# A change to a kernel

A Trainium2 kernel in Tile for eight cores. Each change is traced through the code before it is run; then its result is given, and at the end why.

## The inputs

From the reference program:

~~~python
D_MODEL = 2048
BATCH = 1
SEQ = 256
DEPTH = 1
RMS_EPS = 1e-6
ATTN_HEADS = 16
ATTN_HEAD_DIM = 128
Q_LORA = 512
KV_LORA = 256
IDX_HEADS = 16
IDX_DIM = 64
INDEX_TOPK = 256
Q_BLOCK = 128
SSM_EXPAND = 2
SSM_INNER = SSM_EXPAND * D_MODEL
SSM_HEAD_DIM = 64
SSM_HEADS = SSM_INNER // SSM_HEAD_DIM
SSM_GROUPS = 8
SSM_HEADS_PER_GROUP = SSM_HEADS // SSM_GROUPS
SSM_STATE = 128
SSM_CONV = 4
SSM_CONV_DIM = SSM_INNER + 2 * SSM_GROUPS * SSM_STATE
SSM_CHUNK = 256
PEER_HEADS = 8
PEER_NKEYS = 128
PEER_EXPERTS = PEER_NKEYS * PEER_NKEYS
PEER_KEY_DIM = 128
PEER_TOPK = 16
PEER_BLOCK = 128
IN_WIDTHS = (Q_LORA, KV_LORA, IDX_DIM, IDX_HEADS, SSM_INNER, SSM_CONV_DIM, SSM_HEADS, D_MODEL, D_MODEL)
IN_WIDTH = sum(IN_WIDTHS)
IN_OFFSETS = tuple(int(o) for o in np.cumsum(IN_WIDTHS)[:-1])
kernel_name = "hybrid_dsa_mamba2_peer_block"
~~~

The reference program's inputs, by name, type and shape, before any split over the cores:

~~~text
x: bfloat16 [1, 256, 2048]
g_norm1: bfloat16 [1, 2048]
w_in: bfloat16 [1, 2048, 15248]
g_cq: bfloat16 [1, 512]
g_ckv: bfloat16 [1, 256]
w_uq: bfloat16 [1, 512, 2048]
w_ukv: bfloat16 [1, 256, 4096]
g_qn: bfloat16 [1, 128]
g_kn: bfloat16 [1, 128]
w_iq: bfloat16 [1, 512, 1024]
w_o_attn: bfloat16 [1, 2048, 2048]
conv_w: bfloat16 [1, 4, 6144]
conv_b: bfloat16 [1, 6144]
dt_bias: bfloat16 [1, 64]
a_log: bfloat16 [1, 64]
d_skip: bfloat16 [1, 64]
g_ssm: bfloat16 [1, 4096]
w_o_ssm: bfloat16 [1, 4096, 2048]
w_out: bfloat16 [1, 2048, 2048]
g_norm2: bfloat16 [1, 2048]
w_peer_q: bfloat16 [1, 2048, 2048]
peer_keys: bfloat16 [1, 8, 2, 128, 128]
peer_u: bfloat16 [1, 16384, 2048]
peer_v: bfloat16 [1, 16384, 2048]
~~~

## The kernel

This version passes the check below. Parts that the changes do not touch are left out, as marked.

~~~python
import ml_dtypes
import numpy as np
from concourse import bass, mybir
BF = mybir.dt.bfloat16
F32 = mybir.dt.float32
U32 = mybir.dt.uint32
ALU = mybir.AluOpType
ACT = mybir.ActivationFunctionType
AX = mybir.AxisListType
G8 = [list(range(8))]
EIGHT = ("core_a", "core_b", "hbm")
EPS = 1e-6
NEG = -1.0e30
SENT = -3.0e38
KB = 1024
# ... lines 16 to 24 left out
def _tables():
    selx = np.zeros((8, 128, 2, 4, 32), np.float32)
    nonc = np.zeros((8, 32, 256), np.float32)
    a16 = np.zeros((8, 128, 16), np.float32)
    for c in range(8):
        for tt in range(2):
# ... lines 31 to 33 left out
        a16[c] = 16 * c + np.arange(16)[None, :]
# ... lines 35 to 38 left out
    ident = np.eye(128, dtype=np.float32)
# ... lines 40 to 42 left out
    const = np.concatenate([ident, np.ones((128, 128), np.float32), fold, hm, iota], axis=1)
# ... lines 44 to 49 left out
    constb = np.concatenate([ident, 0.5 * ident, tri, tri, fold8, selrow.reshape(128, 1024)], axis=1)
    return per_core, np.ascontiguousarray(const), constb.astype(ml_dtypes.bfloat16)
def kernel(tc, ins, outs):
    nc = tc.nc
    V, S, P, T, SY = nc.vector, nc.scalar, nc.gpsimd, nc.tensor, nc.sync
    pid = nc.partition_id()
    per_core_np, const_np, constb_np = _tables()
    per_core_d = nc.inline_tensor(per_core_np, name="percore")
    const_d = nc.inline_tensor(const_np, name="constt")
    constb_d = nc.inline_tensor(constb_np, name="consttb")
    with tc.manual_schedule(engines={mybir.EngineType.PE, mybir.EngineType.DVE, mybir.EngineType.Activation, mybir.EngineType.Pool}), tc.sbuf_pool(name="small", bufs=1) as sm, tc.sbuf_pool(name="arena", bufs=1) as ar, \
            tc.psum_pool(name="pa", bufs=3) as ppa, tc.psum_pool(name="pf", bufs=5) as ppf:
        def at(shape, dtype, off, name, bufs=1):
            return ar.tile(shape, dtype, name=name, offset=off, bufs=bufs)
        def pa(shape, dtype=F32):
            return ppa.tile(shape, dtype, name="pa", tag="pa")
        def pf(shape, dtype=F32):
            return ppf.tile(shape, dtype, name="pf", tag="pf")
        def allgather(pairs, pattern="R p f -> S p R f", stream=None):
            with tc.collective(replica_groups=G8, shared_outs=[d for d, _ in pairs], sems=1, stream=stream) as cc:
                n = 0
                for d, s in pairs:
                    n += cc.remote_dma_broadcast_einops(d, s, remote_sem=cc.sems[0], repeat=pattern)
                cc.wait_inc(cc.sems[0], n, acquire=[d for d, _ in pairs])
                return cc.last_trigger
# ... lines 75 to 86 left out
        def ld(out, in_, depth=3, behind=None):
            i = SY.dma_start(out=out, in_=in_).ins
            if behind is not None:
                tc.add_manual_dep(i, behind.ins.name, SYNC, reason="behind a send")
            if chain:
                tc.add_manual_dep(i, chain[-1].name, ORDER, reason="load order")
            if len(chain) >= depth:
                tc.add_manual_dep(i, chain[-depth].name, SYNC, reason="load depth")
            chain.append(i)
            return i
        RA = Region(0, 64 * KB)
        RM = Region(152 * KB, 184 * KB)
        constb = sm.tile([128, constb_np.shape[1]], BF, name="constb")
        S.dma_start(out=constb[:, 0:256], in_=constb_d[:, 0:256])
        identb, identh = constb[:, 0:128], constb[:, 128:256]
# ... lines 102 to 105 left out
        x_d = ins["x"]
        w_in = ins["w_in"]
        for tt in range(2):
            ld(xt[tt][:], x_d[0, tt * 128:(tt + 1) * 128, :])
        vecs = sm.tile([46, 128], BF, name="vecs")
        S.dma_start(out=vecs[0:16, :], in_=ins["g_norm1"][0, :].rearrange("(k p) -> k p", p=128))
# ... lines 112 to 116 left out
        warm = sm.tile([128, 1], BF, name="warm")
        S.activation(warm[:], onesb[:], ACT.Square)
        mhalf = sm.tile([128, 8], F32, name="mhalf")
        V.memset(mhalf[:], -0.5)
# ... lines 121 to 127 stand in the diff
        hm = const[:, 288:292]
        iota = const[:, 292:420]
        cw, cb = ins["conv_w"], ins["conv_b"]
        P.dma_start(out=vecs[36:40, :], in_=cw[0, :, bass.ds(pid * 128 + 4096, 128)])
        P.dma_start(out=vecs[40:41, :], in_=cb[0:1, bass.ds(pid * 128 + 4096, 128)])
        P.dma_start(out=vecs[41:45, :], in_=cw[0, :, bass.ds(pid * 128 + 5120, 128)])
        P.dma_start(out=vecs[45:46, :], in_=cb[0:1, bass.ds(pid * 128 + 5120, 128)])
        for j in range(4):
            S.dma_start(out=vecs[16 + 4 * j:20 + 4 * j, :],
                        in_=cw[0, j, bass.ds(pid * 512, 512)].rearrange("(c p) -> c p", p=128))
# ... lines 138 to 143 stand in the diff
        SY.dma_start(out=hv[:, 0:1], in_=ins["dt_bias"][0, :].rearrange("(h o) -> h o", o=1))
# ... lines 145 to 153 stand in the diff
        V.memset(dch[:], 0.0)
        cins = [RM([128, 259], BF, f"cin{i}") for i in range(6)]
        for i in range(6):
            V.memset(cins[i][:, 0:3], 0.0)
        ths = [RM([128, 256], F32, f"th{i}") for i in range(2)]
        bct = RM([128, 2, 256], BF, "bct")
        xsT = RM([128, 4, 256], BF, "xsT")
        WG0 = RA.cur
        RA.cur += 18 * KB
        WG = Region(WG0, WG0 + 18 * KB)
# ... lines 164 to 166 left out
        cm = [RA([128, 106], F32, f"cm{tt}") for tt in range(2)]
        call = [RA([128, 848], F32, f"call{tt}") for tt in range(2)]
        wiq = RA([128, 4, 1024], BF, "wiq")
        rowv = RA([128, 512 + 256 + 128 + 128 + 512 + 8], BF, "rowv")
        wuq = RA([128, 4, 256], BF, "wuq")
# ... lines 172 to 183 stand in the diff
        xb = [pf([128, 4, 256], BF) for _ in range(4)]
        for tt in range(2):
# ... lines 186 to 191 stand in the diff
        def gmul(k):
            V.tensor_tensor(wgf[:, k], wc[:, k], g1T[:, k].unsqueeze(2).to_broadcast([128, 8, 106]), ALU.mult)
            S.copy(wgh[:, k], wgf[:, k])
        def hts(lo, hi):
            for k in range(lo, hi):
                V.tensor_scalar(hT[:, k, :], xT[:, k, :], g1T[:, k:k + 1], None, ALU.mult)
# ... lines 198 to 203 left out
        lat = [pa([128, 106]) for _ in range(2)]
# ... lines 205 to 218 left out
        def cdiags(*ii):
            for i in ii:
                for j in range(4):
                    S.activation(cdiag[:, i, j, :], identb, ACT.Identity, scale=vH[:, ccol(i, j):ccol(i, j) + 1])
# ... lines 223 to 225 left out
        rst = sm.tile([128, 2], F32, name="rst")
# ... lines 227 to 233 left out
        def bcast_mm(diag):
            b = pa([128, 256])
            for tt in range(2):
# ... lines 237 to 275 stand in the diff
                ld(wg[i][:, 8 * q:8 * q + 8, :],
                   w_in[0, 1024 * q:1024 * q + 1024, bass.ds(pid * 256 + 11152 + 2048 * i, 256)].rearrange("(k p) c -> p k c", p=128))
        nat = [120, 124, 88, 92, 96, 100, 12, 16, 20, 24, 104, 108, 112, 116, 144, 148]
        tra = [28] + nat[:15]
        uT, un = [None] * 16, [None] * 16
        def uload(j, behind=None):
            un[j] = at([128, 4, 512], BF, nat[j] * KB, f"un{j}")
            for g in range(4):
                ld(un[j][32 * g:32 * g + 32], ins["peer_u"][0, j * 128:(j + 1) * 128, 512 * g:512 * g + 512].rearrange("(m k) d -> k m d", k=32),
                   depth=8, behind=behind)
        def utrans(*jj):
            for j in jj:
                uT[j] = at([128, 8, 128, 2], BF, tra[j] * KB, f"uT{j}")
                src = un[j][:].rearrange("p m d -> p (m d)").bitcast(U32).rearrange("p (m h b i) -> p m b h i", m=4, h=2, b=8)
                dst = uT[j][:].rearrange("p b e z -> p (b e z)").bitcast(U32).rearrange("p (b m k) -> p m b k", b=8, m=4)
                for m in range(4):
                    V.transpose(dst[:, m], src[:, m])
# ... lines 293 to 297 left out
        def proj(i):
            b = pf([128, 256])
            for k in range(16):
                lw = wbc[i - 4][:, k, :] if i >= 4 else wxs[i // 2][:, k, (i % 2) * 128:(i % 2 + 1) * 128]
                T.matmul(b[:], lhsT=lw, rhs=hT[:, k, :], start=(k == 0), stop=(k == 15))
            return b
        def cin(i, b):
            V.tensor_tensor(cins[i][:, 3:259], b[:], rstb[:], ALU.mult)
        def conv(i):
            c = pf([128, 256])
            for j in range(4):
                T.matmul(c[:], lhsT=cdiag[:, i, j, :], rhs=cins[i][:, j:j + 256], start=(j == 0), stop=False)
            cc = ccol(i, 4)
            T.matmul(c[:], lhsT=vecs[:], rhs=identh[0:46, cc:cc + 1].to_broadcast([46, 256]), start=False, stop=True)
            S.activation(ths[i % 2 if i < 4 else 0][:], c[:], ACT.Tanh)
            return c
        def cout(i, c):
            V.scalar_tensor_tensor(bct[:, i - 4, :] if i >= 4 else xsT[:, i, :], ths[i % 2 if i < 4 else 0][:], 1.0, c[:], ALU.add, ALU.mult)
        p0 = proj(0)
        hvf = sm.tile([8, 4], F32, name="hvf")
# ... lines 318 to 326 left out
        rsc = sm.tile([128, 2, 2], F32, name="rsc")
        WG = Region(WG0, WG0 + 18 * KB)
        cqn = [WG([128, 512], F32, f"cqn{tt}") for tt in range(2)]
        cqs = [[WG([128, 512], BF, f"cqs{i}_{tt}") for tt in range(2)] for i in range(2)]
        ckn = [WG([128, 256], F32, f"ckn{tt}") for tt in range(2)]
# ... lines 332 to 335 left out
        for tt in range(2):
            S.activation(cj[:], call[tt][:, 0:512], ACT.Square, accum_out=ssc[:, 0, tt:tt + 1], scale=512.0 ** -0.5)
        for tt in range(2):
# ... lines 339 to 342 left out
        p1 = proj(1)
        kxp = pa([128, 256])
        for tt in range(2):
            T.transpose(kxp[:, tt * 128:(tt + 1) * 128], kx2[tt][:].rearrange("p a c -> p (a c)"), ident)
        wb = pa([128, 16])
        for tt in range(2):
            T.matmul(wb[:], lhsT=selx[:, tt, :], rhs=call[tt][:, 832:848], start=(tt == 0), stop=(tt == 1))
        for tt in range(2):
            S.activation(cj[:, 0:256], call[tt][:, 512:768], ACT.Square, accum_out=ssc[:, 1, tt:tt + 1], scale=256.0 ** -0.5)
        for tt in range(2):
            V.scalar_tensor_tensor(cqn[tt][:], call[tt][:, 0:512], rsc[:, 0, tt:tt + 1], rv["g_cq"], ALU.mult, ALU.mult)
# ... lines 354 to 356 left out
        for tt in range(2):
# ... lines 358 to 363 left out
                    T.matmul(sb[:, i, c, :], lhsT=cqs[i][tt][:, c * 128:(c + 1) * 128], rhs=selb[:, tt, :], start=(tt == 0), stop=(tt == 1))
        S.copy(kxT[0][:], kxp[:])
        V.tensor_tensor(kxT[1][:], kxp[:], kxT[0][:], ALU.subtract)
# ... lines 367 to 383 stand in the diff
            for i in range(2):
                for k in range(4):
                    T.matmul(qb[:, h, :], lhsT=wiq[:, k, h * 128:(h + 1) * 128], rhs=csT[i][:, k, :], start=(n == 0), stop=(n == 7))
# ... lines 387 to 398 stand in the diff
            z, g = i // 2, i % 2
            b = pa([128, 256])
            for n, (a, kk) in enumerate(((0, 0), (1, 0), (0, 1))):
                T.matmul(b[:], lhsT=qiT[a][64 * z:64 * z + 64, 4 * g:4 * g + 4, :].rearrange("p h q -> p (h q)"), rhs=kxT[kk][64 * z:64 * z + 64, :], start=(n == 0), stop=(n == 2))
# ... lines 403 to 421 stand in the diff
        def topk():
            for _ in range(8):
                V.max(m8[:], work[:])
                yield
                V.match_replace(work[:], m8[:], work[:], SENT)
                yield
        tk = topk()
        def step(n=1):
# ... lines 430 to 463 stand in the diff
            for i in range(2):
# ... lines 465 to 481 stand in the diff
        cbs = RM([128, 3, 128], BF, "cbs")
        S.copy(cbs[:], cbp[:])
        ex = sm.tile([128, 2, 8], F32, name="ex")
        V.tensor_tensor(ex[:, 0, :], c0b[:], dct[:, 0, 1, :], ALU.subtract)
# ... lines 486 to 538 stand in the diff
                for c in range(4):
                    T.transpose(b[:, i, c, :], cqs[i][tt][:, c * 128:(c + 1) * 128], identb)
            S.copy(cqT[0][:, :, tt * 128:(tt + 1) * 128], b[:, 0])
            V.tensor_copy(cqT[1][:, :, tt * 128:(tt + 1) * 128], b[:, 1])
        b = pa([128, 2, 256])
        for tt in range(2):
            for c in range(2):
# ... lines 546 to 552 stand in the diff
        vv = RA([128, 2, 2, 128], BF, "vv")
        rs8 = sm.tile([128, 2, 4], F32, name="rs8")
        def qkv(tt):
            qp = pa([128, 2, 128])
            n = 0
            for i in range(2):
# ... lines 559 to 565 stand in the diff
                    T.matmul(kp[:].rearrange("p j a d -> p (j a d)"), lhsT=ckT[i][:, k, tt * 128:(tt + 1) * 128], rhs=wukv[:, k, :], start=(n == 0), stop=(n == 3))
                    n += 1
            return qp, kp
        def qkss(tt, qp, kp):
            for j in range(2):
                S.activation(cj[:, 0:128], qp[:, j, :], ACT.Square, accum_out=ss8[:, tt, j:j + 1], scale=128.0 ** -0.5)
            for j in range(2):
                S.activation(cj[:, 0:128], kp[:, j, 0, :], ACT.Square, accum_out=ss8[:, tt, 2 + j:3 + j], scale=128.0 ** -0.5)
            S.copy(vv[:, tt], kp[:, :, 1, :])
            V.tensor_scalar(rs8[:, tt, :], ss8[:, tt, :], EPS, None, ALU.add)
            P.tensor_tensor(rs8[:, tt, :], rs8[:, tt, :], mhalf[:, 0:4], ALU.pow)
        def qknorm(tt, qp, kp):
            for j in range(2):
# ... lines 579 to 584 stand in the diff
        yj = RZ([128, 512], F32, "yj")
        msy = sm.tile([128, 2], F32, name="msy")
        rsy = sm.tile([128, 2], F32, name="rsy")
        RY = Region(cdiag0, cdiag0 + 6 * KB)
        ysT = [RY([128, 4, 128], BF, f"ysT{tt}") for tt in range(2)]
        yns = [RY([128, 512], BF, f"yn{tt}") for tt in range(2)]
        def yout(tt):
            yp = pf([128, 512])
            for h in range(8):
                T.matmul(yp[:, h * 64:(h + 1) * 64], lhsT=wd[tt][:, h, :], rhs=xdt[tt][:, h, :], start=(h == 0), stop=False)
            T.matmul(yp[:], lhsT=identb, rhs=xd[tt][:].rearrange("p h e -> p (h e)"), start=False, stop=True)
            return yp
        def ysq(tt):
            S.activation(yj[:], y2[tt][:], ACT.Square, accum_out=ssy[:, tt:tt + 1])
        def ypow(tt):
            V.tensor_scalar(msy[:, tt:tt + 1], ssy[:, tt:tt + 1], 1.0 / 512, EPS, ALU.mult, ALU.add)
            P.tensor_tensor(rsy[:, tt:tt + 1], msy[:, tt:tt + 1], mhalf[:, 0:1], ALU.pow)
        def ynorm(tt):
            V.scalar_tensor_tensor(yns[tt][:], y2[tt][:], rsy[:, tt:tt + 1], rv["g_ssm"], ALU.mult, ALU.mult)
        def ytrans(tt):
            b = pf([128, 4, 128], BF)
# ... lines 606 to 696 stand in the diff
            for j in range(2):
                for st in range(tt + 1):
                    T.transpose(tb[:, j, st, :], pb[tt][:, j, st * 128:(st + 1) * 128], identb)
            S.copy(pT[:, :, 0:tt + 1, :], tb[:, :, 0:tt + 1, :])
            return pT
        def attout2(tt, pT):
            ob = pa([128, 2, 128])
            for j in range(2):
# ... lines 705 to 717 stand in the diff
        for tt in range(2):
            xz = xown[:, tt, :].rearrange("p (c z) -> p z c", z=2)
            for z in range(2):
                T.transpose(xps[:, tt, z, :], xz[:, z, :], identb)
# ... lines 722 to 735 left out
        halves = [slice(128 * tt, 128 * tt + 128) for tt in range(2)]
        def oattn(tt):
            b = pf([128, 2, 128])
            for mc in range(2):
                for k in range(16):
# ... lines 741 to 747 stand in the diff
                for k in range(32):
# ... lines 749 to 754 stand in the diff
        sq = [RX([128, 2, 128], BF, f"sq{tt}") for tt in range(2)]
        s8 = [RS([8, 128], F32, f"s8_{tt}") for tt in range(2)]
        srow = [RS([1, 128], F32, f"srow{tt}") for tt in range(2)]
# ... lines 758 to 767 left out
        def wosum(tt):
            rb = pa([1, 128])
            for z in range(2):
                T.matmul(rb[:], lhsT=onesb[:], rhs=sq[tt][:, z, :], start=(z == 0), stop=(z == 1))
            S.copy(srow[tt][:], rb[:])
        with tc.collective(replica_groups=G8, shared_outs=[t[:] for t in mxall], sems=2, stream="x") as cc:
# ... lines 774 to 788 stand in the diff
                n = cc.remote_dma_broadcast_einops(xall[:, tt].rearrange("p b z t -> p b (z t)"), x1g[tt][:].rearrange("p z t -> p (z t)"), remote_sem=cc.sems[tt], repeat="R (b i) f -> S (R i) b f", sizes=dict(i=16))
                cc.wait_inc(cc.sems[tt], n, acquire=[xall[:, tt]])
# ... lines 791 to 800 stand in the diff
                cc.wait_inc(cc.sems[2 + tt], n, acquire=[s8[tt][:]])
        kb = pf([128, 2, 128], BF)
        for c in range(2):
            T.transpose(kb[:, c, :], keys[:, c, :], identb)
# ... lines 805 to 815 left out
        for tt in range(2):
# ... lines 817 to 822 left out
        for tt in range(2):
# ... lines 824 to 846 left out
        for tt in range(2):
# ... lines 848 to 941 left out
        def onehot_b(tt, gi):
            boh = at([128, 8, 128, 2], BF, 160 * KB + (gi % 2) * 4 * KB, f"boh{tt}_{gi}")
            V.tensor_tensor(boh[:], tvs(tt)[2][:, 8 * gi:8 * gi + 8, :].unsqueeze(2).to_broadcast([128, 8, 128, 2]),
                            iob[:].unsqueeze(1).to_broadcast([128, 8, 128, 2]), ALU.is_equal)
            return boh
# ... lines 947 to 1023 left out
        with tc.collective(replica_groups=G8, shared_outs=[t[:] for t in x1o], sems=1, stream="r") as cc:
            n = 0
            for tt in range(2):
                n += cc.remote_dma_broadcast_einops(x1o[tt][:], x1k[:, tt, :], remote_sem=cc.sems[0], rearrange="R (S p) f -> S p R f")
            cc.wait_inc(cc.sems[0], n, acquire=[t[:] for t in x1o])
# ... lines 1029 to 1035 left out
        def vchunk(i, q, mids=()):
# ... lines 1037 to 1046 left out
        def reduce(i):
            tt, d0, n = parts[i]
            for q in range(n):
                fb = pa([16, 512])
# ... lines 1051 to 1057 stand in the diff
                cc.wait_inc(cc.sems[i], n, acquire=[yrv[i][:]])
# ... lines 1059 to 1068 stand in the diff
            reduce(0)
            gat(0)
            vchunk(1, 1)
            a2a(1)
# ... lines 1073 to 1082 left out
        for i, (tt, d0, n) in enumerate(parts):
            SY.dma_start(out=out[0, tt * 128:(tt + 1) * 128, d0 * 512:(d0 + n) * 512], in_=fall[i][:])
~~~

## The check

Each version is built for the chip and then run in the instruction-level simulator with its race detector on. The run must end, and the outputs must be finite and agree with the reference within bounds. A version can fail by a data race, a semaphore race, a deadlock, NaN or inf, wrong values, a read of memory that it has not written, or a refusal by the build. The simulator fills memory that was never written with NaN and refuses most reads of bytes that still belong to an earlier tile. Tile gives a tile its slot at its first write; tiles of one tag take their slots in the order in which the code first writes them, while other ready work may be reordered; a deadlock over slots is found when the kernel is built.

## Change 1, to the kernel above

~~~diff
--- before.py
+++ after.py
@@ -121,7 +121,6 @@
         def wslice(off, per, n):
             return w_in[0, :, bass.ds(pid * per + off, n)].rearrange("(k p) c -> p k c", p=128)
         const = sm.tile([128, const_np.shape[1]], F32, name="const")
-        P.dma_start(out=const[:], in_=const_d[:])
         ident = const[:, 0:128]
         ones = const[:, 128:256]
         fold = const[:, 256:288]
@@ -138,6 +137,7 @@
         P.dma_start(out=vecs[32:36, :], in_=cb[0, bass.ds(pid * 512, 512)].rearrange("(c p) -> c p", p=128))
         g2b = sm.tile([128, 2], BF, name="g2b")
         P.dma_start(out=g2b[:], in_=ins["g_norm2"][0, :].rearrange("(p z) -> p z", z=2))
+        P.dma_start(out=const[:], in_=const_d[:])
         wdt = sm.tile([128, 16, 8], BF, name="wdt")
         ld(wdt[:], wslice(11088, 8, 8))
         hv = sm.tile([8, 2], BF, name="hv")
@@ -145,9 +145,7 @@
         SY.dma_start(out=hv[:, 1:2], in_=ins["a_log"][0, :].rearrange("(h o) -> h o", o=1))
         wxs = [at([128, 16, 256], BF, 64 * KB + i * 8 * KB, f"wxs{i}") for i in range(2)]
         ld(wxs[0][:], wslice(4944, 512, 256))
-        ld(constb[:, 256:1552], constb_d[:, 256:1552])
         wbc = [at([128, 16, 128], BF, (80 + 4 * i) * KB, f"wbc{i}") for i in range(2)]
-        ld(wbc[0][:], wslice(9040, 128, 128))
         cdiag0 = RM.cur
         cdiag = RM([128, 6, 4, 128], BF, "cdiag")
         dch = RM([128, 256], BF, "dch")
@@ -172,12 +170,21 @@
         wukv = RA([128, 2, 512], BF, "wukv")
         dcmo = RA.cur
         dcm = RA([8, 4, 256], F32, "dcm")
+        percore = sm.tile([128, per_core_np.shape[2]], F32, name="percore")
+        ld(percore[:], per_core_d[bass.ds(pid, 1), :, :].rearrange("a p f -> (a p) f"))
+        selx = percore[:, 0:256].rearrange("p (t m) -> p t m", t=2)
+        a16 = percore[:, 256:272]
+        nonc = percore[0:32, 272:528]
+        rv = {}
+        o = 0
+        for nm, n in (("g_cq", 512), ("g_ckv", 256), ("g_qn", 128), ("g_kn", 128), ("g_ssm", 512), ("d_skip", 8)):
+            ld(rowv[:, o:o + n], ins[nm][0:1, :].to_broadcast([128, n]), depth=4)
+            rv[nm] = rowv[:, o:o + n]
+            o += n
+        ld(wbc[0][:], wslice(9040, 128, 128))
         xT = at([128, 16, 256], BF, 136 * KB, "xT")
         hT = at([128, 16, 256], BF, 144 * KB, "hT")
         gps = pa([128, 16], BF)
-        T.transpose(gps[:], vecs[0:16, :], identb[0:16, 0:16])
-        g1T = sm.tile([128, 16], F32, name="g1T")
-        V.tensor_copy(g1T[:], gps[:])
         junk = at([128, 2048], BF, 88 * KB, "junk")
         junk2 = at([128, 2048], BF, 92 * KB, "junk2")
         ssq = sm.tile([128, 2], F32, name="ssq")
@@ -186,6 +193,9 @@
             for k in range(16):
                 T.transpose(xb[k // 4][:, k % 4, tt * 128:(tt + 1) * 128], xt[tt][:, k * 128:(k + 1) * 128], identb)
             if tt == 0:
+                T.transpose(gps[:], vecs[0:16, :], identb[0:16, 0:16])
+                g1T = sm.tile([128, 16], F32, name="g1T")
+                V.tensor_copy(g1T[:], gps[:])
                 S.activation(junk[:], xt[0][:], ACT.Square, accum_out=ssq[:, 0:1])
         for q in range(4):
             (S.copy if q % 2 == 0 else V.tensor_copy)(xT[:, 4 * q:4 * q + 4, :], xb[q][:])
@@ -237,39 +247,29 @@
                 T.matmul(b[:, tt * 128:(tt + 1) * 128], lhsT=ones, rhs=diag[:, tt, :], start=True, stop=True)
             return b
         dg = bcast_diag(rst)
-        hts(8, 13)
-        for tt in range(2):
-            V.tensor_scalar(cm[tt][:], lat[tt][:], rst[:, tt:tt + 1], None, ALU.mult)
-        sent = allgather([(call[tt][:].rearrange("p (r c) -> p r c", r=8), cm[tt][:]) for tt in range(2)])
+        hts(8, 10)
+        for tt in range(2):
+            gate_e1 = V.tensor_scalar(cm[tt][:], lat[tt][:], rst[:, tt:tt + 1], None, ALU.mult)
+        allgather([(call[tt][:].rearrange("p (r c) -> p r c", r=8), cm[tt][:]) for tt in range(2)])
         rbp = bcast_mm(dg)
         rstb = sm.tile([128, 256], F32, name="rstb")
-        hts(13, 16)
+        hts(10, 16)
         V.tensor_copy(rstb[:], rbp[:])
         rsth = sm.tile([128, 2], F32, name="rsth")
         V.tensor_scalar(rsth[:], rst[:], 0.5, None, ALU.mult)
-        percore = sm.tile([128, per_core_np.shape[2]], F32, name="percore")
-        ld(percore[:], per_core_d[bass.ds(pid, 1), :, :].rearrange("a p f -> (a p) f"), behind=sent)
-        selx = percore[:, 0:256].rearrange("p (t m) -> p t m", t=2)
-        a16 = percore[:, 256:272]
-        nonc = percore[0:32, 272:528]
-        rv = {}
-        o = 0
-        for nm, n in (("g_cq", 512), ("g_ckv", 256), ("g_qn", 128), ("g_kn", 128), ("g_ssm", 512), ("d_skip", 8)):
-            ld(rowv[:, o:o + n], ins[nm][0:1, :].to_broadcast([128, n]), depth=4)
-            rv[nm] = rowv[:, o:o + n]
-            o += n
         for q in range(2):
-            ld(wiq[:, 2 * q:2 * q + 2, :], ins["w_iq"][0, 256 * q:256 * q + 256, :].rearrange("(k p) c -> p k c", p=128))
+            ld(wiq[:, 2 * q:2 * q + 2, :], ins["w_iq"][0, 256 * q:256 * q + 256, :].rearrange("(k p) c -> p k c", p=128), behind=gate_e1 if q == 0 else None)
+        ld(constb[:, 256:1552], constb_d[:, 256:1552])
         ld(wbc[1][:], wslice(9040 + 1024, 128, 128))
         ld(wxs[1][:], wslice(4944 + 256, 512, 256))
+        ld(wuq[:], ins["w_uq"][0].rearrange("(k p) c -> p k c", p=128))
+        ld(wukv[:], ins["w_ukv"][0].rearrange("(k p) c -> p k c", p=128))
+        xown = RM([128, 2, 256], BF, "xown")
+        ld(xown[:], x_d[0, :, bass.ds(pid * 256, 256)].rearrange("(t p) c -> p t c", p=128))
         wz = at([128, 16, 512], BF, 88 * KB, "wz")
         for i in range(4):
             ld(wz[:, 4 * i:4 * i + 4, :],
                w_in[0, 512 * i:512 * i + 512, bass.ds(pid * 512 + 848, 512)].rearrange("(k p) c -> p k c", p=128))
-        ld(wuq[:], ins["w_uq"][0].rearrange("(k p) c -> p k c", p=128))
-        ld(wukv[:], ins["w_ukv"][0].rearrange("(k p) c -> p k c", p=128))
-        xown = RM([128, 2, 256], BF, "xown")
-        ld(xown[:], x_d[0, :, bass.ds(pid * 256, 256)].rearrange("(t p) c -> p t c", p=128))
         wg = [at([128, 16, 256], BF, (104 + 8 * i) * KB, f"wgate{i}") for i in range(2)]
         for i in range(2):
             for q in range(2):
@@ -367,17 +367,17 @@
         csT = [RA([128, 4, 32], BF, f"csT{i}") for i in range(2)]
         S.copy(csT[0][:], sb[:, 0])
         V.tensor_copy(csT[1][:], sb[:, 1])
-        cin(1, p1)
-        c0 = conv(0)
         S.activation(dcm[:, 2, :], dcm[:, 1, :], ACT.Abs, bias=hvf[:, 0:1])
         S.activation(dcm[:, 2, :], dcm[:, 2, :], ACT.Exp, scale=-1.0)
+        S.activation(dcm[:, 2, :], dcm[:, 2, :], ACT.Ln, bias=1.0)
+        cin(1, p1)
+        V.tensor_scalar(dcm[:, 3, :], dcm[:, 1, :], hvf[:, 0:1], 0.0, ALU.add, ALU.max)
         cin(4, p4)
         wm = sm.tile([128, 2, 2, 4], F32, name="wm")
         for z in range(2):
             V.tensor_tensor(wm[:, z], wb[:].rearrange("p (g a z) -> p z g a", g=2, a=4)[:, z], hm.unsqueeze(1).to_broadcast([128, 2, 4]), ALU.mult)
         w4 = sm.tile([128, 4], F32, name="w4")
         V.tensor_reduce(w4[:], wm[:].rearrange("p z g a -> p (z g) a"), AX.X, ALU.add)
-        cout(0, c0)
         qb = pa([128, 8, 32])
         for h in range(8):
             n = 0
@@ -387,12 +387,13 @@
                     n += 1
         V.tensor_scalar(rsc[:, 1], ssc[:, 1], EPS, None, ALU.add)
         P.tensor_tensor(rsc[:, 1], rsc[:, 1], mhalf[:, 0:2], ALU.pow)
-        V.tensor_scalar(dcm[:, 3, :], dcm[:, 1, :], hvf[:, 0:1], 0.0, ALU.add, ALU.max)
+        V.tensor_tensor(dcm[:, 0, :], dcm[:, 2, :], dcm[:, 3, :], ALU.add)
+        V.tensor_scalar(dcm[:, 2, :], dcm[:, 0, :], hvf[:, 2:3], -1.0, ALU.mult, ALU.mult)
+        V.memset(dcm[:, 3, :], 1.0)
         qiT = [RA([128, 8, 32], BF, f"qiT{i}") for i in range(2)]
         S.copy(qiT[0][:], qb[:])
         V.tensor_tensor(qiT[1][:], qb[:], qiT[0][:], ALU.subtract)
-        S.activation(dcm[:, 2, :], dcm[:, 2, :], ACT.Ln, bias=1.0)
-        cdiags(2, 3)
+        c0 = conv(0)
         rls = [RA([128, 256], F32, f"rl{i}") for i in range(2)]
         scp = pa([32, 256])
         def ilogits(i):
@@ -403,19 +404,32 @@
             V.tensor_scalar(rls[i % 2][:], b[:], 0.0, w4[:, i:i + 1], ALU.max, ALU.mult)
         def ifold(i):
             T.matmul(scp[:], lhsT=fold, rhs=rls[i % 2][:], start=(i == 0), stop=(i == 3))
+        V.tensor_tensor_scan(dcm[:, 1, :], dcm[:, 3, :], dcm[:, 2, :], 0.0, ALU.mult, ALU.add)
         ilogits(0)
         ilogits(1)
-        p5 = proj(5)
+        c1 = conv(1)
+        V.tensor_copy(dch[0:8, :], dcm[:, 1, :])
         ifold(0)
         ilogits(2)
+        V.tensor_tensor(dcm[:, 2, :], dcm[:, 1, :], dch[0:8, :], ALU.subtract)
         ifold(1)
         ilogits(3)
-        V.tensor_tensor(dcm[:, 0, :], dcm[:, 2, :], dcm[:, 3, :], ALU.add)
-        V.tensor_scalar(dcm[:, 2, :], dcm[:, 0, :], hvf[:, 2:3], -1.0, ALU.mult, ALU.mult)
-        cin(5, p5)
-        c4 = conv(4)
+        cout(0, c0)
+        V.tensor_copy(dch[32:40, :], dcm[:, 2, :])
+        dps = pf([128, 2, 2, 8])
+        for tt in range(2):
+            for w in range(2):
+                T.transpose(dps[:, tt, w, :], dcm[:, w, tt * 128:(tt + 1) * 128], ident[0:8, 0:8])
+        p5 = proj(5)
         ifold(2)
         ifold(3)
+        cout(1, c1)
+        V.tensor_tensor(dch[64:72, :], dcm[:, 2, :], dch[32:40, :], ALU.subtract)
+        dct = sm.tile([128, 2, 2, 8], F32, name="dct")
+        V.tensor_copy(dct[:], dps[:])
+        c4 = conv(4)
+        cin(5, p5)
+        cdiags(2, 3)
         work = RA([32, 256], F32, "work")
         V.scalar_tensor_tensor(work[:], nonc, NEG, scp[:], ALU.mult, ALU.add)
         m8 = sm.tile([32, 8], F32, name="m8")
@@ -430,34 +444,11 @@
             for _ in range(n):
                 next(tk, None)
         step()
-        V.memset(dcm[:, 3, :], 1.0)
-        step()
-        V.tensor_tensor_scan(dcm[:, 1, :], dcm[:, 3, :], dcm[:, 2, :], 0.0, ALU.mult, ALU.add)
-        step()
-        V.tensor_copy(dch[0:8, :], dcm[:, 1, :])
-        c1 = conv(1)
         cout(4, c4)
         step()
-        V.tensor_tensor(dcm[:, 2, :], dcm[:, 1, :], dch[0:8, :], ALU.subtract)
         c5 = conv(5)
-        step()
-        V.tensor_copy(dch[32:40, :], dcm[:, 2, :])
-        cout(1, c1)
-        step()
-        V.tensor_tensor(dch[64:72, :], dcm[:, 2, :], dch[32:40, :], ALU.subtract)
-        cout(5, c5)
-        p2 = proj(2)
-        dps = pf([128, 2, 2, 8])
-        for tt in range(2):
-            for w in range(2):
-                T.transpose(dps[:, tt, w, :], dcm[:, w, tt * 128:(tt + 1) * 128], ident[0:8, 0:8])
-        dct = sm.tile([128, 2, 2, 8], F32, name="dct")
-        step()
-        V.tensor_copy(dct[:], dps[:])
         c0b = sm.tile([128, 8], F32, name="c0b")
         dif = at([128, 2, 8, 128], F32, 128 * KB, "dif")
-        step()
-        cin(2, p2)
         dec = at([128, 2, 8, 128], BF, 136 * KB, "dec")
         for hp in range(4):
             b = pf([128, 2, 256])
@@ -465,17 +456,17 @@
                 T.matmul(b[:, i, :], lhsT=selrow[0:72, 2 * hp + i, :], rhs=dch[0:72, :], start=True, stop=False)
                 T.matmul(b[:, i, :], lhsT=identb, rhs=tri2, start=False, stop=True)
             if hp == 1:
-                p3 = proj(3)
+                p2 = proj(2)
             V.tensor_copy(c0b[:, 2 * hp:2 * hp + 2], b[:, :, 127])
             V.tensor_tensor(dif[:, :, 2 * hp:2 * hp + 2, :].rearrange("p t h u -> p h t u"), b[:].rearrange("p h (t u) -> p h t u", t=2),
                             dct[:, :, 1, 2 * hp:2 * hp + 2].rearrange("p t h -> p h t").unsqueeze(3).to_broadcast([128, 2, 2, 128]), ALU.subtract)
             step()
             S.activation(dec[:, :, 2 * hp:2 * hp + 2, :], dif[:, :, 2 * hp:2 * hp + 2, :], ACT.Exp)
+            if hp == 0:
+                cout(5, c5)
             if hp == 2:
-                cin(3, p3)
-                step()
-        c2 = conv(2)
-        c3 = conv(3)
+                cin(2, p2)
+        p3 = proj(3)
         cbp = pf([128, 3, 128])
         for i, (s, t) in enumerate(((0, 0), (1, 1), (0, 1))):
             T.matmul(cbp[:, i, :], lhsT=bct[:, 0, s * 128:(s + 1) * 128], rhs=bct[:, 1, t * 128:(t + 1) * 128], start=True, stop=True)
@@ -486,53 +477,12 @@
         V.tensor_tensor(ex[:, 1, :], dct[:, 1, 1, :], c0b[:], ALU.subtract)
         S.activation(ex[:], ex[:], ACT.Exp)
         step()
-        cout(2, c2)
+        for tt in range(2):
+            V.scalar_tensor_tensor(ckn[tt][:], call[tt][:, 512:768], rsc[:, 1, tt:tt + 1], rv["g_ckv"], ALU.mult, ALU.mult)
+        c2 = conv(2)
         step()
-        cout(3, c3)
-        V.tensor_tensor(ex[:, 0, :], ex[:, 0, :], dct[:, 0, 0, :], ALU.mult)
-        wd = [RM([128, 8, 128], BF, f"wd{tt}") for tt in range(2)]
-        for tt in range(2):
-            V.tensor_tensor(wd[tt][:], dec[:, tt], cbs[:, tt:tt + 1, :].to_broadcast([128, 8, 128]), ALU.mult)
-            step()
-        step(16)
-        m01 = RA([32, 256], BF, "m01")
-        V.scalar_tensor_tensor(m01[:], work[:], -2.0e38, nonc, ALU.is_ge, ALU.max)
-        mall = sm.tile([128, 2, 256], BF, name="mall")
-        allgather([(mall[:, tt, :], m01[16 * tt:16 * tt + 16, :]) for tt in range(2)], "R p f -> S (R p) f")
-        wos = at([128, 32, 256], BF, 64 * KB, "wos")
-        for q in range(4):
-            ld(wos[:, 8 * q:8 * q + 8, :], ins["w_o_ssm"][0, 1024 * q:1024 * q + 1024, :].rearrange("(k p) c -> p k c", p=128))
-        for j in range(2, 6):
-            uload(j)
-        zth = RM([128, 512], F32, "zth")
-        z2 = [RM([128, 512], F32, f"z2_{tt}") for tt in range(2)]
-        def zproj(tt):
-            zp = pf([128, 512])
-            for k in range(16):
-                T.matmul(zp[:], lhsT=hT[:, k, tt * 128:(tt + 1) * 128], rhs=wz[:, k, :], start=(k == 0), stop=(k == 15))
-            return zp
-        def zgate(tt, zp):
-            S.activation(zth[:], zp[:], ACT.Tanh, scale=rsth[:, tt:tt + 1])
-            V.scalar_tensor_tensor(z2[tt][:], zth[:], 1.0, zp[:], ALU.add, ALU.mult)
-        zp0 = zproj(0)
-        xtok = [RM([128, 8, 64], BF, f"xtok{st}") for st in range(2)]
-        xdt = [at([128, 8, 64], BF, (140 + st) * KB, f"xdt{st}") for st in range(3)]
-        xd = [RM([128, 8, 64], BF, f"xd{st}") for st in range(2)]
-        for st in range(2):
-            xp = pf([128, 512], BF)
-            for c in range(4):
-                T.transpose(xp[:, c * 128:(c + 1) * 128], xsT[:, c, st * 128:(st + 1) * 128], identb)
-            S.copy(xtok[st][:].rearrange("p h e -> p (h e)"), xp[:])
-        for tt in range(2):
-            V.scalar_tensor_tensor(ckn[tt][:], call[tt][:, 512:768], rsc[:, 1, tt:tt + 1], rv["g_ckv"], ALU.mult, ALU.mult)
-        for st in range(2):
-            V.tensor_tensor(xdt[st][:], xtok[st][:], dct[:, st, 0, :].unsqueeze(2).to_broadcast([128, 8, 64]), ALU.mult)
-            P.tensor_tensor(xd[st][:], xtok[st][:], rv["d_skip"].unsqueeze(2).to_broadcast([128, 8, 64]), ALU.mult)
-        zgate(0, zp0)
-        V.tensor_tensor(xdt[2][:], xtok[0][:], ex[:, 0, :].unsqueeze(2).to_broadcast([128, 8, 64]), ALU.mult)
-        gq = sm.tile([128, 128], F32, name="gq")
-        V.tensor_scalar(gq[:], rv["g_qn"], 128.0 ** -0.5, None, ALU.mult)
-        zp1 = zproj(1)
+        cin(3, p3)
+        step()
         for tt in range(2):
             b = pa([128, 2, 4, 128], BF)
             for i in range(2):
@@ -546,7 +496,15 @@
                 T.transpose(b[:, c, tt * 128:(tt + 1) * 128], ckn[tt][:, c * 128:(c + 1) * 128], ident)
         S.copy(ckT[0][:], b[:])
         V.tensor_tensor(ckT[1][:], b[:], ckT[0][:], ALU.subtract)
-        zgate(1, zp1)
+        step()
+        cout(2, c2)
+        step()
+        c3 = conv(3)
+        gq = sm.tile([128, 128], F32, name="gq")
+        V.tensor_scalar(gq[:], rv["g_qn"], 128.0 ** -0.5, None, ALU.mult)
+        V.tensor_tensor(ex[:, 0, :], ex[:, 0, :], dct[:, 0, 0, :], ALU.mult)
+        step()
+        cout(3, c3)
         ss8 = sm.tile([128, 2, 4], F32, name="ss8")
         qkn0 = RA.cur
         qkn = [RA([128, 4, 128], F32, f"qkn{tt}") for tt in range(2)]
@@ -559,7 +517,7 @@
                 for k in range(4):
                     T.matmul(qp[:].rearrange("p j d -> p (j d)"), lhsT=cqT[i][:, k, tt * 128:(tt + 1) * 128], rhs=wuq[:, k, :], start=(n == 0), stop=(n == 7))
                     n += 1
-            kp = pa([128, 2, 2, 128])
+            kp = pf([128, 2, 2, 128])
             n = 0
             for i in range(2):
                 for k in range(2):
@@ -579,6 +537,52 @@
                 V.scalar_tensor_tensor(qkn[tt][:, j, :], qp[:, j, :], rs8[:, tt, j:j + 1], gq[:], ALU.mult, ALU.mult)
             for j in range(2):
                 V.scalar_tensor_tensor(qkn[tt][:, 2 + j, :], kp[:, j, 0, :], rs8[:, tt, 2 + j:3 + j], rv["g_kn"], ALU.mult, ALU.mult)
+        qk0 = qkv(0)
+        step()
+        wd = [RM([128, 8, 128], BF, f"wd{tt}") for tt in range(2)]
+        V.tensor_tensor(wd[0][:], dec[:, 0], cbs[:, 0:1, :].to_broadcast([128, 8, 128]), ALU.mult)
+        step()
+        qk1 = qkv(1)
+        V.tensor_tensor(wd[1][:], dec[:, 1], cbs[:, 1:2, :].to_broadcast([128, 8, 128]), ALU.mult)
+        step()
+        qkss(0, *qk0)
+        step(16)
+        m01 = RA([32, 256], BF, "m01")
+        V.scalar_tensor_tensor(m01[:], work[:], -2.0e38, nonc, ALU.is_ge, ALU.max)
+        mall = sm.tile([128, 2, 256], BF, name="mall")
+        allgather([(mall[:, tt, :], m01[16 * tt:16 * tt + 16, :]) for tt in range(2)], "R p f -> S (R p) f")
+        qknorm(0, *qk0)
+        wos = at([128, 32, 256], BF, 64 * KB, "wos")
+        for q in range(4):
+            ld(wos[:, 8 * q:8 * q + 8, :], ins["w_o_ssm"][0, 1024 * q:1024 * q + 1024, :].rearrange("(k p) c -> p k c", p=128))
+        zth = RM([128, 512], F32, "zth")
+        z2 = [RM([128, 512], F32, f"z2_{tt}") for tt in range(2)]
+        def zproj(tt):
+            zp = pf([128, 512])
+            for k in range(16):
+                T.matmul(zp[:], lhsT=hT[:, k, tt * 128:(tt + 1) * 128], rhs=wz[:, k, :], start=(k == 0), stop=(k == 15))
+            return zp
+        def zgate(tt, zp):
+            S.activation(zth[:], zp[:], ACT.Tanh, scale=rsth[:, tt:tt + 1])
+            V.scalar_tensor_tensor(z2[tt][:], zth[:], 1.0, zp[:], ALU.add, ALU.mult)
+        thg = at([128, 4, 256], F32, 60 * KB, "thg")
+        def gate(i):
+            b = pf([128, 256])
+            for k in range(16):
+                T.matmul(b[:], lhsT=wg[i // 2][:, k, (i % 2) * 128:(i % 2 + 1) * 128], rhs=hT[:, k, :], start=(k == 0), stop=(k == 15))
+            return b
+        def gtanh(i, b):
+            V.tensor_tensor(thg[:, i, :], b[:], rstb[:], ALU.mult)
+            S.activation(thg[:, i, :], thg[:, i, :], ACT.Tanh, scale=0.5)
+        qkT = [RA([128, 4, 256], BF, f"qkT{i}") for i in range(2)]
+        assert RA.cur <= 60 * KB, RA.cur / KB
+        def qkt(w):
+            b = pa([128, 2, 256])
+            for j in range(2):
+                for tt in range(2):
+                    T.transpose(b[:, j, tt * 128:(tt + 1) * 128], qkn[tt][:, 2 * w + j, :], ident)
+            S.copy(qkT[0][:, 2 * w:2 * w + 2, :], b[:])
+            V.tensor_tensor(qkT[1][:, 2 * w:2 * w + 2, :], b[:], qkT[0][:, 2 * w:2 * w + 2, :], ALU.subtract)
         ssy = sm.tile([128, 2], F32, name="ssy")
         RZ = Region(128 * KB, 136 * KB)
         y2 = [RZ([128, 512], F32, f"y2_{tt}") for tt in range(2)]
@@ -606,91 +610,10 @@
             for c in range(4):
                 T.transpose(b[:, c, :], yns[tt][:, c * 128:(c + 1) * 128], identb)
             S.copy(ysT[tt][:], b[:])
-        qk0 = qkv(0)
-        yp0 = yout(0)
-        qkss(0, *qk0)
-        V.scalar_tensor_tensor(y2[0][:], z2[0][:], rsth[:, 0:1], yp0[:], ALU.mult, ALU.mult)
-        ysq(0)
-        qk1 = qkv(1)
-        for j in range(6, 10):
-            uload(j)
-        keys = sm.tile([128, 2, 128], BF, name="keys")
-        ld(keys[:], ins["peer_keys"][0, 0].rearrange("c k d -> k c d"))
-        ypow(0)
-        yp1 = yout(1)
-        op = pf([128, 8, 64])
-        T.matmul(op[:].rearrange("p h e -> p (h e)"), lhsT=cbs[:, 2, :], rhs=xdt[2][:].rearrange("p h e -> p (h e)"), start=True, stop=True)
-        qknorm(0, *qk0)
-        ynorm(0)
-        qkss(1, *qk1)
-        yo = at([128, 8, 64], F32, dcmo, "yo")
-        yof = yo[:].rearrange("p h e -> p (h e)")
-        V.tensor_tensor(yo[:], op[:], ex[:, 1, :].unsqueeze(2).to_broadcast([128, 8, 64]), ALU.mult)
-        V.tensor_tensor(yof, yof, yp1[:], ALU.add)
-        qknorm(1, *qk1)
-        V.scalar_tensor_tensor(y2[1][:], z2[1][:], rsth[:, 1:2], yof, ALU.mult, ALU.mult)
-        ysq(1)
-        ypow(1)
-        thg = at([128, 4, 256], F32, 60 * KB, "thg")
-        def gate(i):
-            b = pf([128, 256])
-            for k in range(16):
-                T.matmul(b[:], lhsT=wg[i // 2][:, k, (i % 2) * 128:(i % 2 + 1) * 128], rhs=hT[:, k, :], start=(k == 0), stop=(k == 15))
-            return b
-        def gtanh(i, b):
-            V.tensor_tensor(thg[:, i, :], b[:], rstb[:], ALU.mult)
-            S.activation(thg[:, i, :], thg[:, i, :], ACT.Tanh, scale=0.5)
-        qkT = [RA([128, 4, 256], BF, f"qkT{i}") for i in range(2)]
-        assert RA.cur <= 60 * KB, RA.cur / KB
-        def qkt(w):
-            b = pa([128, 2, 256])
-            for j in range(2):
-                for tt in range(2):
-                    T.transpose(b[:, j, tt * 128:(tt + 1) * 128], qkn[tt][:, 2 * w + j, :], ident)
-            S.copy(qkT[0][:, 2 * w:2 * w + 2, :], b[:])
-            V.tensor_tensor(qkT[1][:, 2 * w:2 * w + 2, :], b[:], qkT[0][:, 2 * w:2 * w + 2, :], ALU.subtract)
-        sall = at([128, 8, 2, 4, 128], BF, 128 * KB, "sall")
-        with tc.collective(replica_groups=G8, shared_outs=[sall[:, :, tt] for tt in range(2)], sems=2, stream="m") as cc:
-            def e3(tt):
-                n = cc.remote_dma_broadcast_einops(sall[:, :, tt].rearrange("p r c t -> p r (c t)"), ysT[tt][:].rearrange("p c t -> p (c t)"),
-                                                   remote_sem=cc.sems[tt], repeat="R p f -> S p R f")
-                cc.wait_inc(cc.sems[tt], n, acquire=[sall[:, :, tt]])
-            g0 = gate(0)
-            ytrans(0)
-            e3(0)
-            ynorm(1)
-            gtanh(0, g0)
-            qkt(0)
-            qkt(1)
-            g1 = gate(1)
-            ytrans(1)
-            e3(1)
-            sent = cc.last_trigger
-        gtanh(1, g1)
         atT = sm.tile([128, 2, 256], BF, name="atT")
-        lgb = []
-        for tt in range(2):
-            sl = 128 * (tt + 1)
-            b = pa([128, 2, 256])
-            for j in range(2):
-                for n, (a, kk) in enumerate(((0, 0), (1, 0), (0, 1))):
-                    T.matmul(b[:, j, 0:sl], lhsT=qkT[a][:, j, tt * 128:(tt + 1) * 128], rhs=qkT[kk][:, 2 + j, 0:sl], start=(n == 0), stop=(n == 2))
-            lgb.append(b)
         lg = [at([128, 2, 256], F32, qkn0 + tt * 2 * KB, f"lg{tt}") for tt in range(2)]
         pb = [at([128, 2, 256], BF, WG0 + (10 + tt) * KB, f"pb{tt}") for tt in range(2)]
         mx = [sm.tile([128, 3, 2], F32, name=f"mx{tt}") for tt in range(2)]
-        for tt in range(2):
-            sl = 128 * (tt + 1)
-            V.scalar_tensor_tensor(lg[tt][:, :, 0:sl], mall[:, tt:tt + 1, 0:sl].to_broadcast([128, 2, sl]), NEG, lgb[tt][:, :, 0:sl], ALU.mult, ALU.add)
-            V.tensor_reduce(mx[tt][:, 0, :], lg[tt][:, :, 0:sl], AX.X, ALU.max, negate=True)
-            for j in range(2):
-                S.activation(lg[tt][:, j, 0:sl], lg[tt][:, j, 0:sl], ACT.Exp, bias=mx[tt][:, 0, j:j + 1], accum_out=mx[tt][:, 1, j:j + 1])
-        for tt in range(2):
-            sl = 128 * (tt + 1)
-            V.reciprocal(mx[tt][:, 2, :], mx[tt][:, 1, :])
-            for j in range(2):
-                V.tensor_scalar(pb[tt][:, j, 0:sl], lg[tt][:, j, 0:sl], mx[tt][:, 2, j:j + 1], None, ALU.mult)
-        g2_ = gate(2)
         def attout(tt):
             pT = at([128, 2, 2, 128], BF, WG0 + (8 + tt) * KB, f"pT{tt}")
             tb = pa([128, 2, 2, 128], BF)
@@ -705,13 +628,87 @@
                 for st in range(tt + 1):
                     T.matmul(ob[:, j, :], lhsT=vv[:, st, j, :], rhs=pT[:, j, st, :], start=(st == 0), stop=(st == tt))
             V.tensor_copy(atT[:, :, tt * 128:(tt + 1) * 128], ob[:])
+        zp0 = zproj(0)
+        qkss(1, *qk1)
+        xtok = [RM([128, 8, 64], BF, f"xtok{st}") for st in range(2)]
+        xdt = [at([128, 8, 64], BF, (140 + st) * KB, f"xdt{st}") for st in range(3)]
+        xd = [RM([128, 8, 64], BF, f"xd{st}") for st in range(2)]
+        for st in range(2):
+            xp = pf([128, 512], BF)
+            for c in range(4):
+                T.transpose(xp[:, c * 128:(c + 1) * 128], xsT[:, c, st * 128:(st + 1) * 128], identb)
+            S.copy(xtok[st][:].rearrange("p h e -> p (h e)"), xp[:])
+        qkt(0)
+        qknorm(1, *qk1)
+        for st in range(2):
+            V.tensor_tensor(xdt[st][:], xtok[st][:], dct[:, st, 0, :].unsqueeze(2).to_broadcast([128, 8, 64]), ALU.mult)
+            P.tensor_tensor(xd[st][:], xtok[st][:], rv["d_skip"].unsqueeze(2).to_broadcast([128, 8, 64]), ALU.mult)
+        V.tensor_tensor(xdt[2][:], xtok[0][:], ex[:, 0, :].unsqueeze(2).to_broadcast([128, 8, 64]), ALU.mult)
+        zp1 = zproj(1)
+        for j in range(2, 10):
+            uload(j)
+        keys = sm.tile([128, 2, 128], BF, name="keys")
+        ld(keys[:], ins["peer_keys"][0, 0].rearrange("c k d -> k c d"))
+        qkt(1)
+        zgate(0, zp0)
+        yp0 = yout(0)
+        lgb = []
+        for tt in range(2):
+            sl = 128 * (tt + 1)
+            b = pa([128, 2, 256])
+            for j in range(2):
+                for n, (a, kk) in enumerate(((0, 0), (1, 0), (0, 1))):
+                    T.matmul(b[:, j, 0:sl], lhsT=qkT[a][:, j, tt * 128:(tt + 1) * 128], rhs=qkT[kk][:, 2 + j, 0:sl], start=(n == 0), stop=(n == 2))
+            lgb.append(b)
+        zgate(1, zp1)
+        V.scalar_tensor_tensor(y2[0][:], z2[0][:], rsth[:, 0:1], yp0[:], ALU.mult, ALU.mult)
+        ysq(0)
+        yp1 = yout(1)
+        op = pf([128, 8, 64])
+        T.matmul(op[:].rearrange("p h e -> p (h e)"), lhsT=cbs[:, 2, :], rhs=xdt[2][:].rearrange("p h e -> p (h e)"), start=True, stop=True)
+        g0 = gate(0)
+        for tt in range(2):
+            sl = 128 * (tt + 1)
+            V.scalar_tensor_tensor(lg[tt][:, :, 0:sl], mall[:, tt:tt + 1, 0:sl].to_broadcast([128, 2, sl]), NEG, lgb[tt][:, :, 0:sl], ALU.mult, ALU.add)
+            V.tensor_reduce(mx[tt][:, 0, :], lg[tt][:, :, 0:sl], AX.X, ALU.max, negate=True)
+            for j in range(2):
+                S.activation(lg[tt][:, j, 0:sl], lg[tt][:, j, 0:sl], ACT.Exp, bias=mx[tt][:, 0, j:j + 1], accum_out=mx[tt][:, 1, j:j + 1])
+        ypow(0)
+        yo = at([128, 8, 64], F32, dcmo, "yo")
+        yof = yo[:].rearrange("p h e -> p (h e)")
+        V.tensor_tensor(yo[:], op[:], ex[:, 1, :].unsqueeze(2).to_broadcast([128, 8, 64]), ALU.mult)
+        for tt in range(2):
+            sl = 128 * (tt + 1)
+            V.reciprocal(mx[tt][:, 2, :], mx[tt][:, 1, :])
+            for j in range(2):
+                V.tensor_scalar(pb[tt][:, j, 0:sl], lg[tt][:, j, 0:sl], mx[tt][:, 2, j:j + 1], None, ALU.mult)
+        V.tensor_tensor(yof, yof, yp1[:], ALU.add)
+        V.scalar_tensor_tensor(y2[1][:], z2[1][:], rsth[:, 1:2], yof, ALU.mult, ALU.mult)
+        ysq(1)
+        ynorm(0)
+        g1 = gate(1)
         pT0, pT1 = attout(0), attout(1)
-        gtanh(2, g2_)
-        g3 = gate(3)
-        attout2(0, pT0)
-        attout2(1, pT1)
+        gtanh(0, g0)
+        ypow(1)
+        sall = at([128, 8, 2, 4, 128], BF, 128 * KB, "sall")
+        with tc.collective(replica_groups=G8, shared_outs=[sall[:, :, tt] for tt in range(2)], sems=2, stream="m") as cc:
+            def e3(tt):
+                n = cc.remote_dma_broadcast_einops(sall[:, :, tt].rearrange("p r c t -> p r (c t)"), ysT[tt][:].rearrange("p c t -> p (c t)"),
+                                                   remote_sem=cc.sems[tt], repeat="R p f -> S p R f")
+                cc.wait_inc(cc.sems[tt], n, acquire=[sall[:, :, tt]])
+            ytrans(0)
+            e3(0)
+            attout2(0, pT0)
+            attout2(1, pT1)
+            ynorm(1)
+            gtanh(1, g1)
+            g2_ = gate(2)
+            ytrans(1)
+            e3(1)
         aall = at([128, 8, 512], BF, WG0, "aall")
         asent = allgather([(aall[:], atT[:].rearrange("p j t -> p (j t)"))])
+        g3 = gate(3)
+        gtanh(2, g2_)
         gtanh(3, g3)
         xTown = sm.tile([128, 2, 2, 128], BF, name="xTown")
         xps = pf([128, 2, 2, 128], BF)
@@ -741,7 +738,6 @@
                     T.matmul(b[:, mc, :], lhsT=woa[:, k, mc * 128:(mc + 1) * 128], rhs=aall[:, k // 2, (k % 2) * 256 + 128 * tt:(k % 2) * 256 + 128 * tt + 128], start=(k == 0), stop=(k == 15))
             tg = thg[:, 0:2, halves[tt]]
             V.scalar_tensor_tensor(tg, tg, 1.0, b[:], ALU.add, ALU.mult)
-            V.tensor_tensor(mix[tt][:], thg[:, 2:4, halves[tt]], tg, ALU.add)
         def ossm(tt):
             b = pf([128, 2, 128])
             for mc in range(2):
@@ -749,6 +745,7 @@
                     T.matmul(b[:, mc, :], lhsT=wos[:, k, mc * 128:(mc + 1) * 128], rhs=sall[:, k // 4, tt, k % 4, :], start=(k == 0), stop=(k == 31))
             tg = thg[:, 2:4, halves[tt]]
             V.scalar_tensor_tensor(tg, tg, 1.0, b[:], ALU.add, ALU.mult)
+            V.tensor_tensor(mix[tt][:], thg[:, 0:2, halves[tt]], tg, ALU.add)
         mix = [RX([128, 2, 128], BF, f"mix{tt}") for tt in range(2)]
         x1T = [sm.tile([128, 2, 128], F32, name=f"x1T{tt}") for tt in range(2)]
         x1g = [RX([128, 2, 128], BF, f"x1g{tt}") for tt in range(2)]
@@ -774,15 +771,15 @@
             def e4(tt):
                 n = cc.remote_dma_broadcast_einops(mxall[tt][:].rearrange("p r m t -> p r (m t)"), mix[tt][:].rearrange("p m t -> p (m t)"), remote_sem=cc.sems[tt], repeat="R p f -> S p R f")
                 cc.wait_inc(cc.sems[tt], n, acquire=[mxall[tt][:]])
-            utrans(0, 1, 2)
+            utrans(0, 1)
+            oattn(0)
+            utrans(2)
+            oattn(1)
+            utrans(3, 4)
             ossm(0)
-            utrans(3)
-            oattn(0)
             e4(0)
-            utrans(4, 5)
+            utrans(5, 6)
             ossm(1)
-            utrans(6)
-            oattn(1)
             e4(1)
         with tc.collective(replica_groups=G8, shared_outs=[xall[:, tt] for tt in range(2)] + [t[:] for t in s8], sems=4, stream="y") as cc:
             def e5(tt):
@@ -791,10 +788,10 @@
             wo(0)
             e5(0)
             utrans(7, 8)
-            wosum(0)
             wo(1)
             e5(1)
             sent = cc.last_trigger
+            wosum(0)
             wosum(1)
             for tt in range(2):
                 n = cc.remote_dma_broadcast_einops(s8[tt][:], srow[tt][:], remote_sem=cc.sems[2 + tt], repeat="R p f -> S (R p) f")
@@ -1051,7 +1048,12 @@
                 T.matmul(fb[:], lhsT=fold8, rhs=yrv[i][:, q * 512:q * 512 + 512], start=True, stop=True)
                 V.tensor_tensor(fin[i][:, q * 512:q * 512 + 512], fb[:], x1o[tt][:].rearrange("p r f -> p (r f)")[:, (d0 + q) * 512:(d0 + q + 1) * 512], ALU.add)
         def g1m(gi):
-            return lambda: gates16(1, gi, onehot_b(1, gi))
+            def go():
+                gates16(1, gi, bohs[gi])
+                if gi + 2 < 8:
+                    bohs[gi + 2] = onehot_b(1, gi + 2)
+            return go
+        bohs = {gi: onehot_b(1, gi) for gi in range(2)}
         with tc.collective(replica_groups=G8, shared_outs=[t[:] for t in yrv + fall], sems=8, stream="v") as cc:
             def a2a(i):
                 n = cc.remote_dma_broadcast_einops(yrv[i][:], ysn[i][:], remote_sem=cc.sems[i], rearrange="R (S p) f -> S (R p) f")
@@ -1059,10 +1061,10 @@
             def gat(i):
                 n = cc.remote_dma_broadcast_einops(fall[i][:], fin[i][:], remote_sem=cc.sems[4 + i], repeat="R p f -> S (R p) f")
                 cc.wait_inc(cc.sems[4 + i], n, acquire=[fall[i][:]])
-            vchunk(0, 0, ((8, g1m(0)),))
-            vchunk(0, 1, ((0, g1m(1)), (5, g1m(2)), (10, g1m(3))))
-            vchunk(0, 2, ((0, g1m(4)), (5, g1m(5)), (10, g1m(6))))
-            vchunk(0, 3, ((0, g1m(7)),))
+            vchunk(0, 0, ((8, g1m(0)), (13, g1m(1))))
+            vchunk(0, 1, ((4, g1m(2)), (9, g1m(3)), (14, g1m(4))))
+            vchunk(0, 2, ((4, g1m(5)), (9, g1m(6)), (14, g1m(7))))
+            vchunk(0, 3)
             finish_gates(1)
             a2a(0)
             vchunk(1, 0)
~~~

### Trace

1. Hunks in order.
- Setup: the `const` load moves later on the Pool queue; the `constb[:, 256:1552]` and `wbc[0]` loads move later on the SP chain; `percore` and `rowv` move earlier.
- `gps`/`g1T` move after the `xt[0]` transposes (one `pa` tile).
- First allgather: the `hts` split changes, `gate_e1` replaces `sent` as the gate, and `wuq`, `wukv`, `xown` load before `wz`.
- SSM middle: the dt chain in `dcm`/`dch`, the convs, `cout`, `dps` (`pf`) and the projections are reordered.
- Attention: the `ckn`, `cqT` and `ckT` work, `qkv`, `qkss`, `qknorm` and `qkt` move up; `kp` moves from `pa` to `pf`.
- z gate, `xtok`, `yout`, logits, softmax, `attout` and the `sall` collective are reordered.
- Mix: `oattn` runs before `ossm`, and the final add into `mix` moves to `ossm`.
- `wosum(0)` moves after `e5(1)`.
- Gates: `bohs` is prefetched two deep in the 4 KiB buffers at 160 KB and 164 KB; the `vchunk` mids change.

2. Setup. `g1T` is created inside `if tt == 0`, and its readers, `gmul` and `hts`, are called later. `percore` is allocated and loaded before `selx`, `a16` and `nonc` are used. The late `constb` columns are tri, fold8 and selrow; their first printed readers are the `hp` loop matmuls, well after the load. The identity columns 0:256 still come from the early ACT queue load. This step closes on `ld(constb[:, 256:1552], ...)` standing before that loop.

3. Can `gate_e1` close a cycle with the load chain? The gated load is `wiq` with q = 0, and every later load is ordered behind it. `gate_e1` is a DVE scaling of `lat`. The printed loads for `wuq`, `wukv`, `xown` and `wz` behind it feed only later work. Where `wc` is loaded is left out. No cycle is visible in the printed lines.

4. dt chain. ACT makes Abs, Exp, then Ln in `dcm[:, 2]`. DVE writes `dcm[:, 3]` as max(dt + bias, 0), adds both into `dcm[:, 0]`, scales into `dcm[:, 2]`, and sets `dcm[:, 3]` to 1. Only then does the scan overwrite `dcm[:, 1]`, whose raw readers (Abs and max) stand earlier. `dps` transposes w = 0 and 1, both final by then. The values are the same as before.

5. PSUM `pf`, five slots, in the conv stretch. The p1 and p4 tiles are freed by `cin(1)` and `cin(4)` before `wm`. Then c0, c1, `dps`, p5 and c4 are first written: five live at most. `cout(0)` on DVE comes after the fourth `rls` write, which needs only `ilogits(3)` and `ifold(1)`, both earlier on the TensorE queue than c4. `ths[0]` is rewritten by the tanh of c4 after `cout(0)` reads it; c5 then waits for `cout(4)`, which stands before `conv(5)`. In the `hp` loop, c5, b0, b1, p2 and b2 make five, and b3 takes a slot freed by `cout(5)` or by the DVE reads of b0. No DVE instruction there waits on a later TensorE one.

6. `pa`, three slots, in the index part. `ilogits(0)`, `ilogits(1)` and `scp` make three; `ilogits(2)` takes the slot its DVE reader freed when writing `rls[0]`. `rls[0]` is rewritten only after `ifold(0)`, which precedes `ilogits(2)` on TensorE. That closes.

7. `ckn` is written by DVE before `conv(2)`; its transposes into `ckT` come later in the code. `rsc[:, 1]` has been raised to its power on Pool much earlier. Closed by the `V.scalar_tensor_tensor(ckn[tt][:], ...)` line standing before the `b = pa([128, 2, 256])` transposes.

8. The attention head, for each `tt`: who writes `qkn`? Only `qknorm(tt, ...)`, through `qkn[tt][:, j, :]` and `qkn[tt][:, 2 + j, :]`. Calls in the new order:
- `qk0 = qkv(0)`, `qk1 = qkv(1)`, `qkss(0, *qk0)`
- allgather of `mall`
- `qknorm(0, *qk0)`, which fills all four rows of `qkn[0]`
- `zp0 = zproj(0)`, `qkss(1, *qk1)`, the `xtok` loop
- `qkt(0)`
- `qknorm(1, *qk1)`
- later `qkt(1)`

9. Does `qkt(0)` need only token half 0? Its argument is `w`, not `tt`. The body is
`for j in range(2): for tt in range(2): T.transpose(b[:, j, tt * 128:(tt + 1) * 128], qkn[tt][:, 2 * w + j, :], ident)`.
By hand with w = 0:
- j = 0, tt = 0 reads `qkn[0][:, 0, :]`, written by `qknorm(0)`.
- j = 0, tt = 1 reads `qkn[1][:, 0, :]`.
- j = 1, tt = 0 reads `qkn[0][:, 1, :]`, written.
- j = 1, tt = 1 reads `qkn[1][:, 1, :]`.

Here `w` selects query (0) or key (1) rows, and both token halves are read each time.

10. Has `qkn[1]` any write before that point? `qkn = [RA([128, 4, 128], F32, f"qkn{tt}") for tt in range(2)]` makes two separate tiles and writes nothing. The only call with tt = 1 is the one on the line after `qkt(0)`. In the old code both `qknorm` calls preceded `qkt(0)`.

11. Could dependency tracking repair the order? Dependencies follow program order of accesses, so the transpose carries no read-after-write edge to `qknorm(1)`; the later write is ordered after the read instead. The DVE order is fixed too: the `qkT[1]` subtraction inside `qkt(0)` stands before the four `qknorm(1)` operations. The two transposes with tt = 1 therefore read a tile to which nothing has been written: its bytes are NaN or belong to an earlier tile. This holds on every schedule and every core.

12. Remaining places, briefly. In `pf` after `kp` moved: kp0, kp1, zp0, xp0 and xp1 fill five slots, and zp1 follows once the xp copies or `qknorm(0)` free one. In `pa`: qp0, qp1 and one `qkt` tile fit three.

13. `sall` at 128 to 144 KB covers `y2` and `xdt`. `ynorm(1)` still reads `y2[1]` inside the collective after `e3(0)`, so peers' writes must be held until that read. On DVE only the two `attout2` copies stand before it there, and their matmuls do not need `sall`. No cycle shows.

14. Mix: `oattn` finishes `thg[:, 0:2]`, `ossm` then finishes `thg[:, 2:4]` and adds both into `mix[tt]` before `e4(tt)`. The sum is unchanged. `wosum(0)` still precedes the sends of `srow`.

15. Gates: `bohs[gi + 2]` is written to buffer gi % 2 after `gates16(1, gi, ...)`. For gi = 0 to 5 this makes 2 to 7, and `finish_gates(1)` comes after gi = 7. The mids reach 14; the `vchunk` loop body is left out, so its length cannot be checked. Whether left-out lines still use the removed early `sent` also cannot be told.

16. Ranking. The certain fault, met in the middle of the kernel, is `qkt(0)` transposing `qkn[1]` one line before `qknorm(1)` first writes it. A slot is given only at the first write, so a build-time stop is a lesser possibility, and NaN in the logits would be the consequence if the read went through. The forecast is a read of memory that was never written or is still another tile's.

Verdict before the run: it reads memory that it has not written, or goes out of bounds (chance of passing: 4 in 100).

### Result

The version produced NaN or inf.

~~~text
concourse.bass_interp.WorkerFailure: Worker process crashed during simulation: 1 (exit code 1), 2 (exit code 1), 3 (exit code 1), 4 (exit code 1), 5 (exit code 1), 6 (exit code 1), 7 (exit code 1), 8 (exit code 1)
Worker 1 raised bass_rust.NonfiniteError: pa_1007 has 32768 nan elements, 50%
(The other workers' errors are in this exception's `raised`, and on stderr.)
~~~

## Trying a fix

Steps 9 to 11 found this fault. The `pa` tile of `qkt(0)` holds 128 × 2 × 256 = 65536 elements; its two blocks transposed from the unwritten `qkn[1]` hold 2 × 128 × 128 = 32768, the message's 50%. `qknorm(1, *qk1)` must precede `qkt(0)`.

~~~diff
--- before.py
+++ after.py
@@ -639,6 +639,6 @@
                 T.transpose(xp[:, c * 128:(c + 1) * 128], xsT[:, c, st * 128:(st + 1) * 128], identb)
             S.copy(xtok[st][:].rearrange("p h e -> p (h e)"), xp[:])
+        qknorm(1, *qk1)
         qkt(0)
-        qknorm(1, *qk1)
         for st in range(2):
             V.tensor_tensor(xdt[st][:], xtok[st][:], dct[:, st, 0, :].unsqueeze(2).to_broadcast([128, 8, 64]), ALU.mult)
~~~

All four rows of `qkn[1]` are now written before `qkt(0)` transposes them, and `qkss(1, *qk1)` already stands earlier, so no new wait closes a cycle. `qkt(1)` already followed both writes. The remaining risk is a later fault in the reordered softmax, `sall`, mix or gate parts, which the NaN hid; their printed orders look sound. Chance of passing: 82 in 100.

The patched version passed the check.

The run confirms that the swap removes the NaN and that the rest of the reordering passes in simulation; the patched version was not run on a chip. The patch cures the fault. It gives up only the early place of `qkt(0)` ahead of `qknorm(1)`: on TensorE, `zproj(1)` now stands behind transposes that wait for `qknorm(1)`. The code shows another place, just before `qkt(1)`, after `zproj(1)`.

## Why change 1 failed

A read takes what program order has written before it. A later write gives an earlier read no dependency on it, and the simulator fills SBUF that was never written with NaN. The first half of the rule comes from how accesses are tracked in the code's order, the second from the simulator. Before the change, both `qknorm` calls stood ahead of `qkt(0)`.

On a chip this would do harm (not run): the printed code never redoes query rows 0:2 of `qkT`, so queries 128 to 255 would be built from leftover bytes.

The trace in hindsight. The trace reached the real cause; steps 8 to 11 decided it, and the patched version bears them out.

The NaN was reported earlier than the logits that step 16 speaks of: the message names a `pa` tile that is half NaN, which is the transpose output. The forecast in step 16 and the verdict named the wrong class of failure: the read of the unwritten tile was not refused, and the check reported the NaN that it returned.

The run reached simulation, which settles step 16's doubt about a build-time stop, and step 11's alternative: the bytes read were NaN, not reported as an earlier tile's. Steps 3 and 15 rested partly on left-out lines (`wc`, the `vchunk` body, `sent`); the patched version shares those changes and passes. Step 16 named no second fault, and none showed.

To carry over. When a helper is moved earlier among per-half producers, expand its loops and check whether its argument selects the half or something else; here `qkt(w)` always reads both `qkn` tiles, so it must follow both `qknorm` calls.
